# A change to a kernel

A Trainium2 kernel in Tile. Each change is traced through the code before it is run; then its result is given, and at the end why.

## The inputs

From the reference program:

~~~python
D_MODEL = 2048
BATCH = 1
SEQ = 256
DEPTH = 1
CHUNK = 64
Q_BLOCK = 128
NORM_EPS = 1e-6
ROPE_THETA = 10000.0
MASK_VALUE = -1e30
HG_HEADS = 4
HG_DK = 128
HG_DV = 128
HG_WIDTH = HG_HEADS * HG_DV
SB_HEADS = 6
SB_DH = 128
SB_WIDTH = SB_HEADS * SB_DH
MLA_HEADS = 6
MLA_NOPE = 128
MLA_ROPE = 64
MLA_V = 128
MLA_Q_RANK = 512
MLA_KV_RANK = 256
MLA_WIDTH = MLA_HEADS * MLA_V
MIX_WIDTH = HG_WIDTH + SB_WIDTH + MLA_WIDTH
IN_SIZES = (HG_HEADS * HG_DK, HG_HEADS * HG_DK, HG_WIDTH, HG_WIDTH,
            SB_WIDTH, SB_WIDTH, SB_WIDTH, MLA_Q_RANK, MLA_KV_RANK + MLA_ROPE)
IN_COLS = 4 * HG_WIDTH + 3 * SB_WIDTH + MLA_Q_RANK + MLA_KV_RANK + MLA_ROPE
D_FF = ((8 * D_MODEL + 3 * 256 - 1) // (3 * 256)) * 256
kernel_name = 'hybrid_hgrn2_stickbreak_mla_block'
_first_inputs = setup_inputs
_narrow_inputs = setup_inputs
~~~

The reference program's inputs, by name, type and shape:

~~~text
x: float32 [1, 256, 2048]
positions: int32 [1, 256]
attn_norm_g: float32 [1, 2048]
w_in: float32 [1, 2048, 5184]
hg_lower_bounds: float32 [1, 512]
hg_norm_g: float32 [1, 512]
sb_norm_g: float32 [1, 768]
mla_q_norm_g: float32 [1, 512]
mla_w_uq: float32 [1, 512, 1152]
mla_kv_norm_g: float32 [1, 256]
mla_w_ukv: float32 [1, 256, 1536]
mla_out_norm_g: float32 [1, 768]
w_o: float32 [1, 2048, 2048]
ffn_norm_g: float32 [1, 2048]
w_gate: float32 [1, 2048, 5632]
w_up: float32 [1, 2048, 5632]
w_down: float32 [1, 5632, 2048]
final_norm_g: float32 [2048]
~~~

## The kernel

This version passes the check below. Parts that the changes do not touch are left out, as marked.

~~~python
import math
from contextlib import ExitStack
import numpy as np
import concourse.bass as bass
import concourse.tile as tile
from concourse import mybir
F32 = mybir.dt.float32
F32R = mybir.dt.float32r
I32 = mybir.dt.int32
AF = mybir.ActivationFunctionType
ALU = mybir.AluOpType
AX = mybir.AxisListType
P = 128
D = 2048
S = 256
DFF = 5632
EPS = 1e-6
LEVELS = (64, 32, 16, 8, 4, 2, 1)
C_HQ, C_HF, C_HI, C_HG = 0, 512, 1024, 1536
C_SQ, C_SK, C_SV, C_CQ, C_CKV = 2048, 2816, 3584, 4352, 4864
G_ATTN, G_FFN, G_HG, G_SB, G_MLA, G_QN, G_KVN, G_END = 0, 16, 32, 36, 42, 48, 52, 54
K_ID, K_T, K_NU, K_NO, K_PM, K_ONE, K_FR, K_END = 0, 128, 256, 384, 512, 640, 641, 642
def _turn_parts():
    from fractions import Fraction
    two_pi = Fraction("6.28318530717958647692528676655900576839433879875021164194988918461563281257")
    rest, parts = 1 / two_pi, []
    for _ in range(5):
        e = math.floor(math.log2(abs(float(rest))))
        unit = Fraction(2) ** (e - 11)
        part = round(rest / unit) * unit
        parts.append(float(part))
        rest -= part
# ... lines 33 to 38 stand in the diff
    nc = tc.nc
    pe, act, dve, pool, sp = nc.tensor, nc.scalar, nc.vector, nc.gpsimd, nc.sync
    dbg = dbg or {}
    es = ExitStack()
    cons = es.enter_context(tc.tile_pool(name="cons", bufs=1))
    slabp = es.enter_context(tc.tile_pool(name="slabp", bufs=4))
    actp = es.enter_context(tc.tile_pool(name="actp", bufs=16))
    resid = es.enter_context(tc.tile_pool(name="resid", bufs=1))
    small = es.enter_context(tc.tile_pool(name="small", bufs=1))
    psA = es.enter_context(tc.tile_pool(name="psA", bufs=4, space=bass.MemoryType.PSUM))
    psM = es.enter_context(tc.tile_pool(name="psM", bufs=4, space=bass.MemoryType.PSUM))
    uid = [0]
    def nm(s):
        uid[0] += 1
        return f"{s}_{uid[0]}"
    def acc_tile():
        return [psA.tile([P, 512], F32, name=nm("acc"), tag="acc") for _ in range(2)]
    def bank():
        return psM.tile([P, 512], F32, name=nm("bank"), tag="bank")
    def act_tile():
        return actp.tile([P, 2, 2, 256], F32R, name=nm("at"), tag="at")
    def sm(n, tag="sm", bufs=24):
        return small.tile([P, n], F32, name=nm(tag), tag=tag, bufs=bufs)
    def tt(o, a, b, op):
        dve.tensor_tensor(o, a, b, op=op)
    def stt(o, a, s, b, op0, op1):
        dve.scalar_tensor_tensor(o, a, s, b, op0=op0, op1=op1)
    def ts(o, a, s1, op0, s2=None, op1=None):
        if op1 is None:
            dve.tensor_scalar(o, a, s1, None, op0=op0)
        else:
            dve.tensor_scalar(o, a, s1, s2, op0=op0, op1=op1)
    ahead = [0]
    def split_w(w, r0, c0, n, pieces=1):
        raw = slabp.tile([P, 2, 512], F32, name=nm("raw"), tag="raw", bufs=4)
        with tc.high_priority(offset=ahead[0]):
            hi = slabp.tile([P, 2, 512], F32R, name=nm("hi"), tag="hi")
            lo = slabp.tile([P, 2, 512], F32R, name=nm("lo"), tag="lo")
            wv = w[r0:r0 + 2 * P, c0:c0 + n].rearrange("(t p) c -> p t c", p=P)
            for j in range(pieces):
                js = slice(j * 2 // pieces, (j + 1) * 2 // pieces)
                sp.dma_start(raw[:, js, :n], wv[:, js, :])
            for j in range(pieces):
                js = slice(j * 2 // pieces, (j + 1) * 2 // pieces)
                act.copy(hi[:, js, :n], raw[:, js, :n])
                tt(lo[:, js, :n], raw[:, js, :n], hi[:, js, :n].bitcast(F32), ALU.subtract)
# ... lines 85 to 90 stand in the diff
            for j in range(2):
                o = acc[b][:, :n]
                ah = at[:, 0, j, b * P:(b + 1) * P]
                al = at[:, 1, j, b * P:(b + 1) * P]
                pe.matmul(o, lhsT=ah, rhs=hi[:, j, :n], start=start and j == 0, stop=False)
                pe.matmul(o, lhsT=ah, rhs=lo[:, j, :n], start=False, stop=False)
                pe.matmul(o, lhsT=al, rhs=hi[:, j, :n], start=False, stop=stop and j == 1)
    def split_act(dst, j, src, g):
        act.activation(dst[:, 0, j, :], src, AF.Copy, scale=g)
        stt(dst[:, 1, j, :], src, g, dst[:, 0, j, :].bitcast(F32), ALU.mult, ALU.subtract)
    def ptt(o, a, b, op):
        pool.tensor_tensor(o, a, b, op=op)
    def pts(o, a, s1, op0, s2=None, op1=None):
        if op1 is None:
            pool.tensor_scalar(o, a, s1, None, op0=op0)
        else:
            pool.tensor_scalar(o, a, s1, s2, op0=op0, op1=op1)
    expo = cons.tile([P, 8], F32, name="expo")
    pool.memset(expo, -0.5)
    def rsqrt_mean(ss, n, cols):
        v = sm(cols)
        ts(v, ss, 1.0 / n, ALU.mult, EPS, ALU.add)
        r = sm(cols)
        pool.tensor_tensor(r, v, expo[:, :cols], op=ALU.pow)
        return r
    gcol = cons.tile([P, G_END], F32, name="gcol")
    sp.dma_start(gcol, gains)
    def gc(base, i):
        return gcol[:, base + i:base + i + 1]
    mix = tc.tile_pool(name="mix", bufs=1)
    mp = mix.__enter__()
    def big(tag, shape=(P, 2, 512), dt=F32, bufs=1):
        return mp.tile(list(shape), dt, name=nm(tag), tag=tag, bufs=bufs)
    K = cons.tile([P, K_END], F32, name="cst")
    M = cons.tile([P, len(LEVELS) * 64], I32, name="msk")
    xts = []
    r1ps = bank()
    sqs = big("scx", (P, 2, 256))
    def load_x(i):
        raw = big(("L1", "L2", "L3", "L4", "L5", "L6", "L7", "L0")[i], (P, 2, 256))
        sp.dma_start(raw, xT[i * 256:(i + 1) * 256, :].rearrange("(t p) n -> p t n", p=P))
        at = act_tile()
        for j in range(2):
            split_act(at, j, raw[:, j, :], gc(G_ATTN, 2 * i + j))
        xts.append((at, raw))
    def sumsq_x(i):
        raw = xts[i][1]
        if i == 0:
            act.activation(sqs, raw, AF.Square)
            return
        sq = big("on", (P, 2, 256), bufs=2)
        act.activation(sq, raw, AF.Square)
        pool.tensor_tensor(sqs, sqs, sq, op=ALU.add)
        if i == 7:
            for b in range(2):
                for j in range(2):
                    pe.matmul(r1ps[:, b:b + 1], lhsT=sqs[:, j, b * P:(b + 1) * P], rhs=K[:, K_ONE:K_ONE + 1],
                              start=(j == 0), stop=(j == 1))
    def proj_in(c0, n, hook=None):
        acc = acc_tile()
        for i in range(8):
            if hook:
                hook(i)
            gemm_slab(acc, w_in, i * 256, c0, n, xts[i][0], i == 0, i == 7, 2 if hook and i == 0 else 1)
        return acc
    def transpose4(src, dst=None):
        ps = bank()
        for j, row in enumerate(src):
            for b, s in enumerate(row):
                pe.transpose(ps[:, j * 256 + b * P: j * 256 + (b + 1) * P], s, K[:, K_ID:K_ID + P])
        return ps
    act.preload_act_table_set(LOGEXP)
    lb = big("qk2", (P, 512), bufs=2)
    oml = big("qk2", (P, 512), bufs=2)
    def lower_bounds():
        lt = big("sq", (P, 512), bufs=2)
        sp.dma_start(lb, lbraw.partition_broadcast(P))
        tt(lb, lb, lb, ALU.subtract)
        act.activation(lt, lb, AF.Exp)
        act.activation(lt, lt, AF.Ln)
        tt(lb, lb, lt, ALU.subtract)
        act.activation(lb, lb, AF.Exp)
        tt(lb, lb, lb, ALU.subtract)
        ts(oml, lb, -1.0, ALU.mult, 1.0, ALU.add)
    def first_hook(i):
        load_x(i)
        if i == 3:
            lower_bounds()
        if i == 5:
            sp.dma_start(K, cst)
        if i >= 1:
            sumsq_x(i - 1)
    acc = proj_in(C_HF, 512, first_hook)
    ahead[0] = AHEAD
    sumsq_x(7)
    ss1 = sm(2)
    act.copy(ss1, r1ps[:, 0:2])
    r1 = rsqrt_mean(ss1, D, 2)
    nr1 = sm(2, "nr1", 1)
    ts(nr1, r1, -1.0, ALU.mult)
    rq1 = sm(2, "rq1", 1)
    ts(rq1, r1, 128.0 ** -0.5, ALU.mult)
    sp.dma_start(M, msk)
    def rt(i):
        return resid.tile([P, 2, 512], F32, name=nm("R"), tag=f"R{i}")
    posi = big("sA", (P, 256), bufs=6).bitcast(I32)
    sp.dma_start(posi, pos.partition_broadcast(P))
# ... lines 198 to 207 stand in the diff
    pool.memset(turn, 0.0)
    tmp0 = big("sA", (P, 256), bufs=6)
    tmp1 = big("sA", (P, 256), bufs=6)
    for src, cnt in ((angh, 5), (angl, 4)):
        for k in range(cnt):
            pts(tmp0, src, TURN[k], ALU.mult, MAGIC, ALU.add)
            pts(tmp0, tmp0, -MAGIC, ALU.add)
            pts(tmp1, src, TURN[k], ALU.mult)
            ptt(tmp1, tmp1, tmp0, ALU.subtract)
            ptt(turn, turn, tmp1, ALU.add)
            pts(tmp0, turn, MAGIC, ALU.add, -MAGIC, ALU.add)
            ptt(turn, turn, tmp0, ALU.subtract)
    pts(fr[:, 0, :], turn, 0.25, ALU.add)
    pts(tmp0, fr[:, 0, :], MAGIC, ALU.add, -MAGIC, ALU.add)
    ptt(fr[:, 0, :], fr[:, 0, :], tmp0, ALU.subtract)
    pts(fr, fr, 0.49999994, ALU.min, -0.49999994, ALU.max)
    f = rt(0)
    kn = big("L0")
    for b in range(2):
        act.activation(f[:, b, :], acc[b], AF.Sigmoid, scale=r1[:, b:b + 1])
        act.activation(kn[:, b, :], acc[b], AF.Sigmoid, scale=nr1[:, b:b + 1])
    tc.keep_in_program_order(act.preload_act_table_set(LOGEXP))
    omlb = oml.unsqueeze(1).broadcast_to([P, 2, 512])
# ... lines 231 to 237 stand in the diff
    act.activation(la, la, AF.Ln)
    ts(lc, f, 2.0 ** 60, ALU.mult, 1.0, ALU.min)
# ... lines 240 to 287 stand in the diff
        tt(e0, ref, g0, ALU.subtract)
        if m == 64:
            act.activation(e0, e0, AF.Exp)
            act.activation(e1, g1, AF.Exp)
        else:
            tt(e1, g1, ref, ALU.subtract)
            act.activation(E, E, AF.Exp)
        k0, _ = halves(kT, m)
        _, q1 = halves(qT, m)
# ... lines 297 to 332 stand in the diff
        act.activation(hv[:, b, :], acc[b], AF.Copy, scale=r1[:, b:b + 1])
    def finish(po, g0, rS=None, gate=None):
        po = po.rearrange("p (b h v) -> p (b h) v", b=2, h=2)
        sq = big("sq", (P, 512), bufs=2).rearrange("p (r v) -> p r v", r=4)
        act.activation(sq, po, AF.Square)
        ss = sm(4)
        dve.tensor_reduce(ss, sq, axis=AX.X, op=ALU.add)
        if rS is not None:
            tt(ss, ss, rS, ALU.mult)
            tt(ss, ss, rS, ALU.mult)
        r = rsqrt_mean(ss, P, 4)
        if rS is not None:
            r2 = sm(4)
            tt(r2, r, rS, ALU.mult)
            r = r2
        on = big("on", (P, 512), bufs=2).rearrange("p (r v) -> p r v", r=4)
        tt(on, po, r.unsqueeze(2).broadcast_to([P, 4, P]), ALU.mult)
# ... lines 350 to 366 stand in the diff
                h = 2 * hp + j
                o = po[:, b * 256 + j * P: b * 256 + (j + 1) * P]
# ... lines 369 to 375 stand in the diff
    for b in range(2):
        act.activation(cq[:, b, :], acc[b], AF.Copy, scale=r1[:, b:b + 1])
        junk = big("sq", (P, 512), bufs=2)
        act.activation(junk, cq[:, b, :], AF.Square, accum_out=ssq[:, b:b + 1])
    rq = rsqrt_mean(ssq, 512, 2)
# ... lines 381 to 394 stand in the diff
        dve.tensor_copy(ckv[:, b, 320:384], ckv[:, b, 256:320])
        junk = big("sq", (P, 512), bufs=2)
        act.activation(junk[:, 0:256], ckv[:, b, 0:256], AF.Square, accum_out=sskv[:, b:b + 1])
# ... lines 398 to 411 stand in the diff
        hl = [split_w(w, i * 256, c0, n * P) for i in range(len(ats))]
# ... lines 413 to 466 stand in the diff
        for b in range(2):
            for j in range(2):
                h = 2 * pair + j
                g, hh = divmod(h, 3)
                v = sqk["v", g]
                A = sbA[h]
                cs = slice(hh * P, (hh + 1) * P)
                o = po[:, b * 256 + j * P: b * 256 + (j + 1) * P]
# ... lines 475 to 486 stand in the diff
            for j in range(2):
                pe.matmul(ps[:, j * 256:(j + 1) * 256], lhsT=K[:, K_PM:K_PM + P], rhs=rope[:, 2 * i + j, :], start=True, stop=True)
            sw.append(ps)
        for i in range(2):
            t = big("sq", (P, 2, 256), bufs=2)
            tt(t, sw[i].rearrange("p (a n) -> p a n", a=2), sinb.broadcast_to([P, 2, 256]), ALU.mult)
# ... lines 493 to 515 stand in the diff
                tsl = slice(tb * P, (tb + 1) * P)
                o = s[:, c0:c0 + ns]
                pe.matmul(o, lhsT=qnT[g][:, hh, tsl], rhs=knT[g][:, hh, 0:ns], start=True, stop=False)
                pe.matmul(o, lhsT=rope[bp, h // 2, tsl], rhs=rope[bp, 3, 0:ns], start=False, stop=True)
            dve.memset(s[0:64, 64:128], -1e30)
            dve.memset(s[0:64, 320:384], -1e30)
            mx = sm(2)
# ... lines 523 to 536 stand in the diff
            pe.matmul(o, lhsT=pT[:, P:256], rhs=mv[g][:, 0, cs], start=True, stop=False)
# ... lines 538 to 592 stand in the diff
    for g in range(2, 4):
        a = acc_tile()
        wo_part(a, g, early, True, False)
        wo_part(a, g, finalk, False, True)
        wo_end(a, g)
    if "x2" in dbg:
        for g in range(4):
            sp.dma_start(dbg["x2"][:, g * 512:(g + 1) * 512].rearrange("(b p) c -> p b c", p=P), x2[g])
# ... lines 601 to 621 stand in the diff
            at = act_tile() if n < 8 else late.tile([P, 2, 2, 256], F32R, name=nm("ht"), tag="ht", bufs=14)
# ... lines 623 to 629 stand in the diff
    for g in range(4):
        a = acc_tile()
        held = 4 if g == 3 else 0
        for k in range(22 - held):
            gemm_slab(a, w_down, k * 256, g * 512, 512, hid[k], k == 0, k == 21)
        hl = [split_w(w_down, k * 256, g * 512, 512) for k in range(22 - held, 22)]
        for b in range(2):
            for i, k in enumerate(range(22 - held, 22)):
                gemm_mm(a, hl[i], 512, hid[k], False, k == 21, (b,))
        t = x2[g]
        for b in range(2):
            tt(t[:, b, :], t[:, b, :], a[b], ALU.add)
            junk = late.tile([P, 512], F32, name=nm("junk"), tag="junk", bufs=1)
            act.activation(junk, t[:, b, :], AF.Square, accum_out=ss3[:, 2 * g + b:2 * g + b + 1])
            tt(t[:, b, :], t[:, b, :], gf[:, g * 512:(g + 1) * 512], ALU.mult)
    for b in range(2):
        ssum = sm(1)
        dve.tensor_reduce(ssum, ss3.rearrange("p (g b) -> p b g", b=2)[:, b, :], axis=AX.X, op=ALU.add)
        r3 = rsqrt_mean(ssum, D, 1)
        for g in (3, 0, 1, 2):
            o = x2[g][:, b, :]
            if g % 2:
                ts(o, o, r3, ALU.mult)
            else:
                act.activation(o, o, AF.Copy, scale=r3)
            sp.dma_start(out[b * P:(b + 1) * P, g * 512:(g + 1) * 512], o)
    es.close()
def _constants():
    i = np.arange(P)
    cst = np.zeros((P, K_END), np.float32)
    cst[:, K_ID:K_ID + P] = np.eye(P)
    cst[:, K_T:K_T + P] = (i[:, None] <= i[None, :]) & (i[:, None] // 64 == i[None, :] // 64)
    cst[:, K_NU:K_NU + P] = -(i[:, None] >= i[None, :]).astype(np.float32)
    cst[:, K_NO:K_NO + P] = -1.0
    for p in range(P):
        if p % 64 < 32:
            cst[p + 32, K_PM + p] = -1.0
        else:
            cst[p - 32, K_PM + p] = 1.0
    cst[:, K_ONE] = 1.0
    cst[:, K_FR] = (10000.0 ** (-np.arange(0, 64, 2) / 64)).astype(np.float32)[i % 32]
    msk = np.zeros((P, len(LEVELS), 64), np.int32)
    for li, m in enumerate(LEVELS):
        j = np.arange(64)
        t = (j // m) * 2 * m + m + j % m
        msk[:, li, :] = (i[:, None] // (2 * m) == t[None, :] // (2 * m)) & (i[:, None] % (2 * m) < m)
    return cst, msk.reshape(P, -1)
def arrays_of(inputs):
    g = lambda n: np.asarray(inputs[n])
    asc = np.ascontiguousarray
    col = lambda n: g(n).reshape(-1, P).T
    gains = np.concatenate([col(n) for n in ("attn_norm_g", "ffn_norm_g", "hg_norm_g", "sb_norm_g", "mla_out_norm_g",
                                             "mla_q_norm_g", "mla_kv_norm_g")], axis=1)
    uq = g("mla_w_uq")[0].reshape(512, 6, 192)
    uq = np.concatenate([uq[:, :, :128].reshape(512, 768), uq[:, :, 128:].reshape(512, 384)], axis=1)
    ukv = g("mla_w_ukv")[0].reshape(256, 6, 2, 128).transpose(0, 2, 1, 3).reshape(256, 1536)
    cst, msk = _constants()
    x = g("x")[0]
    return {
        "x": asc(x), "xT": asc(x.T), "pos": asc(g("positions")[0]), "gains": asc(gains), "fgain": asc(g("final_norm_g")),
        "lbraw": asc(g("hg_lower_bounds")[0]), "w_in": asc(g("w_in")[0]), "w_uq": asc(uq), "w_ukv": asc(ukv),
        "w_o": asc(g("w_o")[0]), "w_gate": asc(g("w_gate")[0]), "w_up": asc(g("w_up")[0]), "w_down": asc(g("w_down")[0]),
# ... lines 692 to 704 left out
~~~

## The check

Each version is built for the chip and then run in the instruction-level simulator with its race detector on. The run must end, and the outputs must be finite and agree with the reference within bounds. A version can fail by a data race, a semaphore race, a deadlock, NaN or inf, wrong values, a read of memory that it has not written, or a refusal by the build. The simulator fills memory that was never written with NaN and refuses most reads of bytes that still belong to an earlier tile. Tile gives a tile its slot at its first write; tiles of one tag take their slots in the order in which the code first writes them, while other ready work may be reordered; a deadlock over slots is found when the kernel is built.

## Change 1, to the kernel above

~~~diff
--- before.py
+++ after.py
@@ -33,6 +33,8 @@
     return parts
 TURN = _turn_parts()
 AHEAD = 400
+WIDTH = 2
+SABBUFS = 3
 MAGIC = 12582912.0
 LOGEXP = "natural_log_exp_and_others"
 def build(tc, x, xT, pos, gains, fgain, lbraw, w_in, w_uq, w_ukv, w_o, w_gate, w_up, w_down, cst, msk, out, dbg=None):
@@ -85,6 +87,16 @@
         return hi, lo
     def gemm_slab(acc, w, r0, c0, n, at, start, stop, pieces=1):
         gemm_mm(acc, split_w(w, r0, c0, n, pieces), n, at, start, stop)
+        tick()
+    tasks = []
+    spawn = tasks.append
+    def tick():
+        for t in tasks[:WIDTH]:
+            if next(t, tasks) is tasks:
+                tasks.remove(t)
+    def flush():
+        while tasks:
+            tick()
     def gemm_mm(acc, hilo, n, at, start, stop, bs=(0, 1)):
         hi, lo = hilo
         for b in bs:
@@ -198,10 +210,10 @@
     ang = big("sA", (P, 256), bufs=6)
     tc.keep_in_program_order(pool.tensor_copy(ang, posi))
     pts(ang, ang, K[:, K_FR:K_FR + 1], ALU.mult)
-    angh = big("spl", (P, 256), F32R, bufs=2)
+    angh = big("spl", (P, 256), F32R, bufs=SABBUFS)
     act.copy(angh, ang)
     angh = angh.bitcast(F32)
-    angl = big("spl", (P, 256), bufs=2)
+    angl = big("spl", (P, 256), bufs=SABBUFS)
     ptt(angl, ang, angh, ALU.subtract)
     fr = big("cs", (P, 2, 256))
     turn = fr[:, 1, :]
@@ -231,7 +243,6 @@
     lbb = lb.unsqueeze(1).broadcast_to([P, 2, 512])
     tt(f, f, omlb, ALU.mult)
     tt(f, f, lbb, ALU.add)
-    tt(kn, kn, omlb, ALU.mult)
     la = rt(1)
     lc = rt(2)
     ts(la, f, 2.0 ** -60, ALU.max)
@@ -240,48 +251,41 @@
     ts(lc, lc, 2.0 ** -64, ALU.max)
     act.activation(lc, lc, AF.Ln)
     tt(la, la, lc, ALU.add)
+    tt(kn, kn, omlb, ALU.mult)
     gT = big("L1", (P, 4, 256))
     kT = big("L2", (P, 4, 256))
-    for hp in range(2):
-        ps = bank()
-        for j in range(2):
-            h = 2 * hp + j
-            for b in range(2):
-                pe.matmul(ps[:, j * 256 + b * P: j * 256 + (b + 1) * P], lhsT=la[:, b, h * P:(h + 1) * P],
-                          rhs=K[:, K_T:K_T + P], start=True, stop=True)
-        act.copy(gT[:, 2 * hp:2 * hp + 2, :], ps.rearrange("p (h n) -> p h n", h=2))
-        ps = transpose4([[kn[:, b, (2 * hp + j) * P:(2 * hp + j + 1) * P] for b in range(2)] for j in range(2)])
-        act.copy(kT[:, 2 * hp:2 * hp + 2, :], ps.rearrange("p (h n) -> p h n", h=2))
+    def natural_T(dst, src, hp):
+        ps = transpose4([[src[:, b, (2 * hp + j) * P:(2 * hp + j + 1) * P] for b in range(2)] for j in range(2)])
+        act.copy(dst[:, 2 * hp:2 * hp + 2, :], ps.rearrange("p (h n) -> p h n", h=2))
+    def hg_decay():
+        yield
+        yield
+        yield
+        for hp in range(2):
+            ps = bank()
+            for j in range(2):
+                h = 2 * hp + j
+                for b in range(2):
+                    pe.matmul(ps[:, j * 256 + b * P: j * 256 + (b + 1) * P], lhsT=la[:, b, h * P:(h + 1) * P],
+                              rhs=K[:, K_T:K_T + P], start=True, stop=True)
+            act.copy(gT[:, 2 * hp:2 * hp + 2, :], ps.rearrange("p (h n) -> p h n", h=2))
+            natural_T(kT, kn, hp)
+    spawn(hg_decay())
     acc = proj_in(C_HQ, 512)
     qn = big("L3")
     qT = big("L4", (P, 4, 256))
     for b in range(2):
         act.activation(qn[:, b, :], acc[b], AF.Copy, scale=r1[:, b:b + 1])
-    for hp in range(2):
-        ps = transpose4([[qn[:, b, (2 * hp + j) * P:(2 * hp + j + 1) * P] for b in range(2)] for j in range(2)])
-        act.copy(qT[:, 2 * hp:2 * hp + 2, :], ps.rearrange("p (h n) -> p h n", h=2))
-    qk = rt(3)
-    tt(qk, qn, kn, ALU.mult)
-    dg = sm(8, "dg", 1)
-    for b in range(2):
-        dve.tensor_reduce(dg.rearrange("p (h b) -> p b h", b=2)[:, b, :], qk[:, b, :].rearrange("p (h k) -> p h k", h=4),
-                          axis=AX.X, op=ALU.add)
-    sc = big("L5", (P, 8, P))
-    tt(sc, K[:, K_ID:K_ID + P].unsqueeze(1).broadcast_to([P, 8, P]),
-       dg.unsqueeze(2).broadcast_to([P, 8, P]), ALU.mult)
     def halves(t, m):
         v = t.rearrange("p h (n two m) -> p (h n) two m", two=2, m=m)
         return v[:, :, 0, :], v[:, :, 1, :]
-    X64 = None
-    for li, m in enumerate(LEVELS):
+    sc = big("L5", (P, 8, P))
+    scx = big("scx", (P, 4, 128))
+    def level_parts(li):
+        m = LEVELS[li]
         n = 1024 // (2 * m)
-        E = rt(li % 2 if li else 0).rearrange("p a (h n) -> p (a h) n", n=256)
-        X = rt(3) if li == 0 else rt(2) if li % 2 else big("L6")
-        if li:
-            X = X.rearrange("p a (h n) -> p (a h) n", n=256)
-        else:
-            X = X.rearrange("p a (h n) -> p (a h) n", n=256)
-            X64 = X
+        E = rt(li % 2).rearrange("p a (h n) -> p (a h) n", n=256)
+        X = (rt(3) if li == 0 else rt(2) if li % 2 else big("L6")).rearrange("p a (h n) -> p (a h) n", n=256)
         g0, g1 = halves(gT, m)
         e0, e1 = halves(E, m)
         ref = g0[:, :, m - 1:m].broadcast_to([P, n, m])
@@ -297,36 +301,63 @@
         x0, x1 = halves(X, m)
         tt(x0, e0, k0, ALU.mult)
         tt(x1, e1, q1, ALU.mult)
+        return X
+    def level_scores(li, X):
+        m = LEVELS[li]
         ps = bank()
         for h in range(4):
             for b in range(2):
                 hb = 2 * h + b
-                xb = X[:, h, b * P:(b + 1) * P]
                 _, xr = halves(X[:, h:h + 1, b * P:(b + 1) * P], m)
-                pe.matmul(ps[:, hb * 64:(hb + 1) * 64], lhsT=xb, rhs=xr, start=True, stop=True)
+                pe.matmul(ps[:, hb * 64:(hb + 1) * 64], lhsT=X[:, h, b * P:(b + 1) * P], rhs=xr, start=True, stop=True)
         nb = 64 // m
         dve.copy_predicated(
             sc.rearrange("p hb (n two m) -> p hb n two m", two=2, m=m)[:, :, :, 1, :],
             M[:, li * 64:(li + 1) * 64].rearrange("p (n m) -> p n m", m=m).unsqueeze(1).broadcast_to([P, 8, nb, m]),
             ps.rearrange("p (hb n m) -> p hb n m", n=nb, m=m))
-    eg = sm(8, "eg", 1)
-    act.activation(eg.rearrange("p (h c) -> p h c", c=2), gT[:, :, 127:192:64], AF.Exp)
-    egv = eg.rearrange("p (h c) -> p h c", c=2)
-    ec = big("ec", (P, 4, 128))
-    tt(ec[:, :, 0:64], gT[:, :, 127:128].broadcast_to([P, 4, 64]), gT[:, :, 64:128], ALU.subtract)
-    act.activation(ec[:, :, 0:64], ec[:, :, 0:64], AF.Exp)
-    act.activation(ec[:, :, 64:128], gT[:, :, 128:192], AF.Exp)
-    kc = big("kc", (P, 4, 128))
-    qc = big("qc", (P, 4, 128))
-    tt(kc[:, :, 0:64], X64[:, :, 0:64], egv[:, :, 0:1].broadcast_to([P, 4, 64]), ALU.mult)
-    tt(kc[:, :, 64:128], ec[:, :, 0:64], kT[:, :, 64:128], ALU.mult)
-    tt(qc[:, :, 0:64], ec[:, :, 64:128], qT[:, :, 128:192], ALU.mult)
-    tt(qc[:, :, 64:128], X64[:, :, 192:256], egv[:, :, 1:2].broadcast_to([P, 4, 64]), ALU.mult)
-    ps = bank()
-    for h in range(4):
-        pe.matmul(ps[:, h * P:(h + 1) * P], lhsT=kc[:, h, :], rhs=qc[:, h, :], start=True, stop=True)
-    scx = big("scx", (P, 4, 128))
-    act.copy(scx, ps.rearrange("p (h n) -> p h n", h=4))
+    def cross_parts(X64):
+        eg = sm(8, "eg", 1).rearrange("p (h c) -> p h c", c=2)
+        act.activation(eg, gT[:, :, 127:192:64], AF.Exp)
+        ec = big("ec", (P, 4, 128))
+        tt(ec[:, :, 0:64], gT[:, :, 127:128].broadcast_to([P, 4, 64]), gT[:, :, 64:128], ALU.subtract)
+        act.activation(ec[:, :, 0:64], ec[:, :, 0:64], AF.Exp)
+        act.activation(ec[:, :, 64:128], gT[:, :, 128:192], AF.Exp)
+        kc = big("kc", (P, 4, 128))
+        qc = big("qc", (P, 4, 128))
+        tt(kc[:, :, 0:64], X64[:, :, 0:64], eg[:, :, 0:1].broadcast_to([P, 4, 64]), ALU.mult)
+        tt(kc[:, :, 64:128], ec[:, :, 0:64], kT[:, :, 64:128], ALU.mult)
+        tt(qc[:, :, 0:64], ec[:, :, 64:128], qT[:, :, 128:192], ALU.mult)
+        tt(qc[:, :, 64:128], X64[:, :, 192:256], eg[:, :, 1:2].broadcast_to([P, 4, 64]), ALU.mult)
+        return kc, qc
+    def hg_scores():
+        yield
+        for hp in range(2):
+            natural_T(qT, qn, hp)
+        qk = rt(3)
+        tt(qk, qn, kn, ALU.mult)
+        dg = sm(8, "dg", 1)
+        for b in range(2):
+            dve.tensor_reduce(dg.rearrange("p (h b) -> p b h", b=2)[:, b, :], qk[:, b, :].rearrange("p (h k) -> p h k", h=4),
+                              axis=AX.X, op=ALU.add)
+        tt(sc, K[:, K_ID:K_ID + P].unsqueeze(1).broadcast_to([P, 8, P]),
+           dg.unsqueeze(2).broadcast_to([P, 8, P]), ALU.mult)
+        X = level_parts(0)
+        yield
+        kc, qc = cross_parts(X)
+        yield
+        for li in range(len(LEVELS)):
+            nxt = level_parts(li + 1) if li + 1 < len(LEVELS) else None
+            if li == 1:
+                ps = bank()
+                for h in range(4):
+                    pe.matmul(ps[:, h * P:(h + 1) * P], lhsT=kc[:, h, :], rhs=qc[:, h, :], start=True, stop=True)
+                act.copy(scx, ps.rearrange("p (h n) -> p h n", h=4))
+            level_scores(li, X)
+            X = nxt
+            yield
+            if li % 2:
+                yield
+    spawn(hg_scores())
     acc = proj_in(C_HI, 512)
     hv = big("L7")
     for b in range(2):
@@ -350,17 +381,20 @@
         if gate is not None:
             tt(on.rearrange("p (b h) v -> p b h v", b=2), on.rearrange("p (b h) v -> p b h v", b=2),
                gate.rearrange("p b (h v) -> p b h v", h=2), ALU.mult)
+        return on
+    mixT = {}
+    def deliver(on, k, g0):
         ps = transpose4([[on[:, 2 * b + h, :] for b in range(2)] for h in range(2)])
         at = act_tile()
         for h in range(2):
             split_act(at, h, ps[:, h * 256:(h + 1) * 256], gc(g0, h))
-        return at
+        mixT[k] = at
     acc = proj_in(C_HG, 512)
+    flush()
     hg = big("L3")
     for b in range(2):
         act.activation(hg[:, b, :], acc[b], AF.Silu, scale=r1[:, b:b + 1])
-    mixT = {}
-    for hp in range(2):
+    def hg_out(hp):
         po = bank()
         for b in range(2):
             for j in range(2):
@@ -369,7 +403,12 @@
                 pe.matmul(o, lhsT=sc[:, 2 * h + b, :], rhs=hv[:, b, h * P:(h + 1) * P], start=True, stop=(b == 0))
                 if b == 1:
                     pe.matmul(o, lhsT=scx[:, h, :], rhs=hv[:, 0, h * P:(h + 1) * P], start=False, stop=True)
-        mixT[hp] = finish(po, G_HG + 2 * hp, gate=hg[:, :, hp * 256:(hp + 1) * 256])
+        on = finish(po, G_HG + 2 * hp, gate=hg[:, :, hp * 256:(hp + 1) * 256])
+        yield
+        yield
+        deliver(on, hp, G_HG + 2 * hp)
+    spawn(hg_out(0))
+    spawn(hg_out(1))
     acc = proj_in(C_CQ, 512)
     cq = big("L0")
     ssq = sm(2)
@@ -381,14 +420,19 @@
     for b in range(2):
         ts(cq[:, b, :], cq[:, b, :], rq[:, b:b + 1], ALU.mult)
     cqT = []
-    for i in range(2):
-        ps = transpose4([[cq[:, b, (2 * i + j) * P:(2 * i + j + 1) * P] for b in range(2)] for j in range(2)])
-        at = act_tile()
-        for j in range(2):
-            split_act(at, j, ps[:, j * 256:(j + 1) * 256], gc(G_QN, 2 * i + j))
-        cqT.append(at)
+    def cq_T():
+        yield
+        yield
+        for i in range(2):
+            ps = transpose4([[cq[:, b, (2 * i + j) * P:(2 * i + j + 1) * P] for b in range(2)] for j in range(2)])
+            at = act_tile()
+            for j in range(2):
+                split_act(at, j, ps[:, j * 256:(j + 1) * 256], gc(G_QN, 2 * i + j))
+            cqT.append(at)
+    spawn(cq_T())
     acc = proj_in(C_CKV, 320)
-    ckv = big("ckv", (P, 2, 384))
+    flush()
+    ckv = rt(3)[:, :, 0:384]
     sskv = sm(2)
     for b in range(2):
         act.activation(ckv[:, b, 0:320], acc[b][:, 0:320], AF.Copy, scale=r1[:, b:b + 1])
@@ -398,14 +442,9 @@
     rkv = rsqrt_mean(sskv, 256, 2)
     for b in range(2):
         ts(ckv[:, b, 0:256], ckv[:, b, 0:256], rkv[:, b:b + 1], ALU.mult)
-    ps = transpose4([[ckv[:, b, j * P:(j + 1) * P] for b in range(2)] for j in range(2)])
-    ckvT = act_tile()
-    for j in range(2):
-        split_act(ckvT, j, ps[:, j * 256:(j + 1) * 256], gc(G_KVN, j))
     rope = big("L6", (P, 4, 256))
-    ps = transpose4([[ckv[:, b, 256:384] for b in range(2)]])
-    act.copy(rope[:, 3, :], ps[:, 0:256])
     tc.keep_in_program_order(act.activation(fr, fr, AF.Sin, scale=6.2831845))
+    tc.keep_in_program_order(act.preload_act_table_set(LOGEXP))
     cosb = fr[:, 0:1, :]
     sinb = fr[:, 1:2, :]
     def up_T(w, c0, ats, dst, n):
@@ -413,54 +452,52 @@
         a = [t.rearrange("p (c n) -> p c n", n=256) for t in acc_tile()]
         last = 2 * len(ats) - 1
         for h in range(n):
+            o = a[h // 2][:, h % 2, :]
+            ws = slice(h * P, (h + 1) * P)
             for i, at in enumerate(ats):
                 hi, lo = hl[i]
                 for j in range(2):
-                    ws = slice(h * P, (h + 1) * P)
-                    pe.matmul(a[h // 2][:, h % 2, :], lhsT=hi[:, j, ws], rhs=at[:, 0, j, :], start=(2 * i + j == 0), stop=False)
-                    pe.matmul(a[h // 2][:, h % 2, :], lhsT=hi[:, j, ws], rhs=at[:, 1, j, :], start=False, stop=False)
-                    pe.matmul(a[h // 2][:, h % 2, :], lhsT=lo[:, j, ws], rhs=at[:, 0, j, :], start=False, stop=(2 * i + j == last))
-        act.copy(dst[:, 0:2, :], a[0])
+                    pe.matmul(o, lhsT=hi[:, j, ws], rhs=at[:, 0, j, :], start=(2 * i + j == 0), stop=False)
+                    pe.matmul(o, lhsT=hi[:, j, ws], rhs=at[:, 1, j, :], start=False, stop=False)
+                    pe.matmul(o, lhsT=lo[:, j, ws], rhs=at[:, 0, j, :], start=False, stop=(2 * i + j == last))
+        act.copy(dst[:, 0:2, :], a[0].rearrange("p c n -> p (c n)"))
         act.copy(dst[:, 2:3, :], a[1][:, 0:1, :])
     sqk = {}
-    def sb_qk(g):
-        for nme, c0, r in (("q", C_SQ, rq1), ("k", C_SK, r1)):
-            a = proj_in(c0 + g * 384, 384)
-            t = rt(2 * g + (nme == "k"))[:, :, 0:384]
-            for b in range(2):
-                act.activation(t[:, b, :], a[b][:, :384], AF.Copy, scale=r[:, b:b + 1])
-            sqk[nme, g] = t
-    def sb_v(g):
-        a = proj_in(C_SV + g * 384, 384)
-        t = big(("L0", "L4")[g], (P, 2, 384))
-        for b in range(2):
-            act.activation(t[:, b, :], a[b][:, :384], AF.Copy, scale=r1[:, b:b + 1])
-        sqk["v", g] = t
     sbA = {}
+    def sb_proj(nme, g):
+        c0, r = {"q": (C_SQ, rq1), "k": (C_SK, r1), "v": (C_SV, r1)}[nme]
+        a = proj_in(c0 + g * 384, 384)
+        t = big(("L0", "L4")[g], (P, 2, 384)) if nme == "v" else rt(2 * g + (nme == "k"))[:, :, 0:384]
+        for b in range(2):
+            act.activation(t[:, b, :], a[b][:, :384], AF.Copy, scale=r[:, b:b + 1])
+        sqk[nme, g] = t
+    def select_diag(t):
+        v = t.rearrange("p (c n) -> p c n", n=P)[:, 0:3:2, :]
+        pool.affine_select(v, v, pattern=[[0, 2], [1, P]], compare_op=ALU.is_gt, fill=0.0, base=0, channel_multiplier=-1)
     def sb_scores(h):
         g, hh = divmod(h, 3)
         cs = slice(hh * P, (hh + 1) * P)
         ps = transpose4([[sqk[nme, g][:, b, cs] for b in range(2)] for nme in "qk"])
         qk2 = big("qk2", (P, 2, 256), bufs=2)
         act.copy(qk2, ps.rearrange("p (a n) -> p a n", a=2))
+        yield
         z = bank()
         pe.matmul(z[:, 0:256], lhsT=qk2[:, 1, 0:P], rhs=qk2[:, 0, :], start=True, stop=False, skip_group_check=True)
         pe.matmul(z[:, 256:384], lhsT=qk2[:, 1, P:256], rhs=qk2[:, 0, P:256], start=False, stop=False, skip_group_check=True)
-        ab = big("sab", (P, 384), bufs=2)
+        ab = big("sab", (P, 384), bufs=SABBUFS)
         act.activation(ab, z[:, 0:384], AF.Abs)
         act.activation(ab, ab, AF.Exp, scale=-1.0)
         act.activation(ab, ab, AF.Ln, bias=1.0)
-        spl = big("spl", (P, 384), bufs=2)
+        spl = big("spl", (P, 384), bufs=SABBUFS)
         stt(spl, z[:, 0:384], 0.0, ab, ALU.max, ALU.add)
-        dgv = spl.rearrange("p (c n) -> p c n", n=P)[:, 0:3:2, :]
-        pool.affine_select(dgv, dgv, pattern=[[0, 2], [1, P]], compare_op=ALU.is_gt, fill=0.0, base=0, channel_multiplier=-1)
-        pe.matmul(z[:, 0:256], lhsT=K[:, K_NU:K_NU + P], rhs=spl[:, 0:256], start=False, stop=False, skip_group_check=True)
-        pe.matmul(z[:, 256:384], lhsT=K[:, K_NU:K_NU + P], rhs=spl[:, 256:384], start=False, stop=True, skip_group_check=True)
+        select_diag(spl)
+        yield
+        yield
+        pe.matmul(z[:, 0:384], lhsT=K[:, K_NU:K_NU + P], rhs=spl, start=False, stop=False, skip_group_check=True)
         pe.matmul(z[:, 128:256], lhsT=K[:, K_NO:K_NO + P], rhs=spl[:, 256:384], start=False, stop=True, skip_group_check=True)
         A = big("sA", (P, 384), bufs=6)
         act.activation(A, z[:, 0:384], AF.Exp)
-        dga = A.rearrange("p (c n) -> p c n", n=P)[:, 0:3:2, :]
-        pool.affine_select(dga, dga, pattern=[[0, 2], [1, P]], compare_op=ALU.is_gt, fill=0.0, base=0, channel_multiplier=-1)
+        select_diag(A)
         sbA[h] = A
     def sb_out(pair):
         po = bank()
@@ -475,12 +512,24 @@
                 pe.matmul(o, lhsT=A[:, b * P:(b + 1) * P], rhs=v[:, 0, cs], start=True, stop=(b == 0))
                 if b == 1:
                     pe.matmul(o, lhsT=A[:, 256:384], rhs=v[:, 1, cs], start=False, stop=True)
-        mixT[2 + pair] = finish(po, G_SB + 2 * pair)
+        on = finish(po, G_SB + 2 * pair)
+        yield
+        yield
+        deliver(on, 2 + pair, G_SB + 2 * pair)
     qnT = [big("L2", (P, 3, 256)), big("L1", (P, 3, 256))]
     knT = [big("L4", (P, 3, 256)), big("L5", (P, 3, 256))]
     mv = [big("L7", (P, 2, 384)), big("L3", (P, 2, 384))]
-    def mla_q():
+    ckvT = act_tile()
+    def mla_proj():
+        yield
+        ps = transpose4([[ckv[:, b, j * P:(j + 1) * P] for b in range(2)] for j in range(2)])
+        for j in range(2):
+            split_act(ckvT, j, ps[:, j * 256:(j + 1) * 256], gc(G_KVN, j))
+        ps = transpose4([[ckv[:, b, 256:384] for b in range(2)]])
+        act.copy(rope[:, 3, :], ps[:, 0:256])
         up_T(w_uq, 768, cqT, rope[:, 0:3, :], 3)
+        yield
+        yield
         sw = []
         for i in range(2):
             ps = bank()
@@ -493,23 +542,22 @@
             rv = rope[:, 2 * i:2 * i + 2, :]
             tt(rv, rv, cosb.broadcast_to([P, 2, 256]), ALU.mult)
             tt(rv, rv, t, ALU.add)
-        up_T(w_uq, 0, cqT, qnT[0], 3)
-        up_T(w_uq, 384, cqT, qnT[1], 3)
-    def mla_kv():
-        up_T(w_ukv, 0, [ckvT], knT[0], 3)
-        up_T(w_ukv, 384, [ckvT], knT[1], 3)
         for g in range(2):
+            yield
+            up_T(w_uq, g * 384, cqT, qnT[g], 3)
+        for g in range(2):
+            yield
+            up_T(w_ukv, g * 384, [ckvT], knT[g], 3)
             a = acc_tile()
-            gemm_slab(a, w_ukv, 0, 768 + g * 384, 384, ckvT, True, True)
+            gemm_mm(a, split_w(w_ukv, 0, 768 + g * 384, 384), 384, ckvT, True, True)
             for b in range(2):
                 act.copy(mv[g][:, b, :], a[b][:, 0:384])
     scale = 192.0 ** -0.5
     def mla_pair(pair):
-        po = bank()
         S4 = sm(4)
-        for j in range(2):
-            h = 2 * pair + j
-            g, hh = divmod(h, 3)
+        heads = [(2 * pair + j, *divmod(2 * pair + j, 3)) for j in range(2)]
+        pr = []
+        for j, (h, g, hh) in enumerate(heads):
             bp = slice(64 * (h % 2), 64 * (h % 2) + 64)
             s = bank()
             for c0, tb, ns in ((0, 0, 128), (128, 1, 256)):
@@ -523,14 +571,24 @@
             dve.tensor_reduce(mx[:, 0:1], s[:, 0:128], axis=AX.X, op=ALU.max)
             dve.tensor_reduce(mx[:, 1:2], s[:, 128:384], axis=AX.X, op=ALU.max)
             ts(mx, mx, -scale, ALU.mult)
-            p = big("sab", (P, 384), bufs=2)
+            p = big("sab", (P, 384), bufs=SABBUFS)
             act.activation(p[:, 0:128], s[:, 0:128], AF.Exp, bias=mx[:, 0:1], scale=scale, accum_out=S4[:, j:j + 1])
             act.activation(p[:, 128:384], s[:, 128:384], AF.Exp, bias=mx[:, 1:2], scale=scale, accum_out=S4[:, 2 + j:3 + j])
+            pr.append(p)
+        yield
+        yield
+        pTs = []
+        for p in pr:
             ps = bank()
             for i in range(3):
                 pe.transpose(ps[:, i * P:(i + 1) * P], p[:, i * P:(i + 1) * P], K[:, K_ID:K_ID + P])
-            pT = big("spl", (P, 384), bufs=2)
+            pT = big("spl", (P, 384), bufs=SABBUFS)
             act.copy(pT, ps[:, 0:384])
+            pTs.append(pT)
+        yield
+        po = bank()
+        for j, (h, g, hh) in enumerate(heads):
+            pT = pTs[j]
             cs = slice(hh * P, (hh + 1) * P)
             pe.matmul(po[:, j * P:(j + 1) * P], lhsT=pT[:, 0:P], rhs=mv[g][:, 0, cs], start=True, stop=True)
             o = po[:, 256 + j * P:256 + (j + 1) * P]
@@ -538,55 +596,64 @@
             pe.matmul(o, lhsT=pT[:, 256:384], rhs=mv[g][:, 1, cs], start=False, stop=True)
         rS = sm(4)
         dve.reciprocal(rS, S4)
-        mixT[5 + pair] = finish(po, G_MLA + 2 * pair, rS=rS)
-    tc.keep_in_program_order(act.preload_act_table_set(LOGEXP))
-    sb_qk(0)
-    mla_q()
-    mla_kv()
-    for h in range(3):
-        sb_scores(h)
-    for p in range(3):
-        mla_pair(p)
-    sb_qk(1)
+        on = finish(po, G_MLA + 2 * pair, rS=rS)
+        yield
+        yield
+        deliver(on, 5 + pair, G_MLA + 2 * pair)
+    spawn(mla_proj())
+    sb_proj("q", 0)
+    sb_proj("k", 0)
+    flush()
+    for i in range(3):
+        spawn(sb_scores(i))
+        spawn(mla_pair(i))
+    sb_proj("q", 1)
+    sb_proj("k", 1)
     for h in range(3, 6):
-        sb_scores(h)
-    sb_v(0)
-    sb_out(0)
-    sb_v(1)
-    sb_out(1)
-    sb_out(2)
-    if "mixT" in dbg:
-        for i in range(8):
-            sp.dma_start(dbg["mixT"][i], mixT[i].bitcast(F32))
-    mix.__exit__(None, None, None)
-    late = es.enter_context(tc.tile_pool(name="late", bufs=2))
+        spawn(sb_scores(h))
+    sb_proj("v", 0)
+    flush()
+    spawn(sb_out(0))
+    sb_proj("v", 1)
+    flush()
+    spawn(sb_out(1))
+    spawn(sb_out(2))
     x2 = []
     for g in range(4):
         t = rt(g)
         sp.dma_start(t, x[:, g * 512:(g + 1) * 512].rearrange("(b p) c -> p b c", p=P))
         x2.append(t)
-    x2T = []
+    x2T = {}
     ss2 = sm(8, "ss2", 1)
     early = (0, 1, 5, 6, 7)
     finalk = (2, 3, 4)
     def wo_part(a, g, ks, first, last):
         for i, k in enumerate(ks):
             gemm_slab(a, w_o, k * 256, g * 512, 512, mixT[k], first and i == 0, last and i == len(ks) - 1)
+    accs = [acc_tile(), acc_tile()]
+    for g in range(2):
+        wo_part(accs[g], g, early, True, False)
+    flush()
+    if "mixT" in dbg:
+        for i in range(8):
+            sp.dma_start(dbg["mixT"][i], mixT[i].bitcast(F32))
+    mix.__exit__(None, None, None)
+    late = es.enter_context(tc.tile_pool(name="late", bufs=2))
     def wo_end(a, g):
         t = x2[g]
         for b in range(2):
             tt(t[:, b, :], t[:, b, :], a[b], ALU.add)
             junk = late.tile([P, 512], F32, name=nm("junk"), tag="junk", bufs=1)
             act.activation(junk, t[:, b, :], AF.Square, accum_out=ss2[:, 2 * g + b:2 * g + b + 1])
-        for i in range(2):
-            ps = transpose4([[t[:, b, (2 * i + j) * P:(2 * i + j + 1) * P] for b in range(2)] for j in range(2)])
-            at = act_tile()
-            for j in range(2):
-                split_act(at, j, ps[:, j * 256:(j + 1) * 256], gc(G_FFN, 4 * g + 2 * i + j))
-            x2T.append(at)
-    accs = [acc_tile(), acc_tile()]
-    for g in range(2):
-        wo_part(accs[g], g, early, True, False)
+        def turn_x2():
+            yield
+            for i in range(2):
+                ps = transpose4([[t[:, b, (2 * i + j) * P:(2 * i + j + 1) * P] for b in range(2)] for j in range(2)])
+                at = act_tile()
+                for j in range(2):
+                    split_act(at, j, ps[:, j * 256:(j + 1) * 256], gc(G_FFN, 4 * g + 2 * i + j))
+                x2T[2 * g + i] = at
+        spawn(turn_x2())
     for g in range(2):
         wo_part(accs[g], g, finalk, False, True)
         wo_end(accs[g], g)
@@ -601,21 +668,14 @@
     ssum = sm(2)
     dve.tensor_reduce(ssum, ss2.rearrange("p (g b) -> p b g", b=2), axis=AX.X, op=ALU.add)
     r2 = rsqrt_mean(ssum, D, 2)
-    hid = []
+    hid = {}
     def ff(w, c0):
         a = acc_tile()
         for i in range(8):
             gemm_slab(a, w, i * 256, c0, 512, x2T[i], i == 0, i == 7)
         return a
-    for g in range(11):
-        a = ff(w_gate, g * 512)
-        sg = late.tile([P, 2, 512], F32, name=nm("sg"), tag="sg", bufs=1)
-        for b in range(2):
-            act.activation(sg[:, b, :], a[b], AF.Silu, scale=r2[:, b:b + 1])
-        a = ff(w_up, g * 512)
-        hh = late.tile([P, 2, 512], F32, name=nm("hh"), tag="hh", bufs=1)
-        for b in range(2):
-            stt(hh[:, b, :], a[b], r2[:, b:b + 1], sg[:, b, :], ALU.mult, ALU.mult)
+    def turn_hid(g, hh):
+        yield
         for i in range(2):
             ps = transpose4([[hh[:, b, (2 * i + j) * P:(2 * i + j + 1) * P] for b in range(2)] for j in range(2)])
             n = 2 * g + i
@@ -623,7 +683,17 @@
             pv = ps.rearrange("p (j n) -> p j n", j=2)
             act.copy(at[:, 0, :, :], pv)
             tt(at[:, 1, :, :], pv, at[:, 0, :, :].bitcast(F32), ALU.subtract)
-            hid.append(at)
+            hid[n] = at
+    for g in range(11):
+        a = ff(w_gate, g * 512)
+        sg = late.tile([P, 2, 512], F32, name=nm("sg"), tag="sg", bufs=1)
+        for b in range(2):
+            act.activation(sg[:, b, :], a[b], AF.Silu, scale=r2[:, b:b + 1])
+        a = ff(w_up, g * 512)
+        hh = late.tile([P, 2, 512], F32, name=nm("hh"), tag="hh", bufs=1)
+        for b in range(2):
+            stt(hh[:, b, :], a[b], r2[:, b:b + 1], sg[:, b, :], ALU.mult, ALU.mult)
+        spawn(turn_hid(g, hh))
     gf = late.tile([P, D], F32, name="gf", bufs=1)
     sp.dma_start(gf, fgain.partition_broadcast(P))
     ss3 = sm(8, "ss3", 1)
~~~

### Trace

1. Hunks in diff order.
 - Constants `WIDTH = 2`, `SABBUFS = 3`.
 - `gemm_slab` ends with `tick()`; `tasks`, `spawn`, `tick`, `flush` are new.
 - Tag `spl` goes from 2 to 3 slots.
 - `tt(kn, kn, omlb, ALU.mult)` moves below the `la` sum.
 - The HGRN2 part becomes generators `hg_decay`, `hg_scores`, `hg_out`. They touch, among others, tags L0 to L7, R0 to R3, `kc`, `qc`, `ec`, `scx` and PSUM tag `bank`.
 - `cq_T` becomes a task; `ckv` moves from its own tag to `rt(3)`.
 - The log/exp preload moves up behind Sin.
 - `up_T` hoists `o`, `ws` and changes the source of its first copy.
 - `sb_scores`, `sb_out`, `mla_proj`, `mla_pair` become tasks; two `K_NU` matmuls become one of 384 columns; tag `sab` goes to 3.
 - The x reload and early `w_o` work move before `mix.__exit__`.
 - `turn_x2` and `turn_hid` are deferred; `x2T` and `hid` become dicts.

2. Scheduler. `for t in tasks[:WIDTH]` iterates over a copy, so `tasks.remove(t)` skips nobody. `next(t, tasks) is tasks` is true only at exhaustion, since the yields give None. No task calls `gemm_slab` (`mla_proj` uses `gemm_mm`), so a running generator is never re-entered.

3. `hg_decay`: three bare yields, body on tick 4 of 8 in `proj_in(C_HQ)`. It writes gT and kT before `hg_scores` exists. The moved `kn` product precedes the spawn, so `natural_T(kT, kn, hp)` reads the scaled kn.

4. `hg_scores` over C_HI: tick 2 does qT, dg, sc and level 0; tick 3 `cross_parts`; tick 4 parts 1 and scores 0; tick 5 parts 2, the kc/qc matmuls and scores 1. Could a later X overwrite an earlier one? X is R3 (0), R2 (1), L6 (2), R2 (3), L6 (4), R2 (5), L6 (6). Parts 3 are emitted after `level_scores(1, X)`, the last reader of the earlier R2; parts 4 likewise follow scores 2. E alternates R0 and R1, and R1's `la` was last read by the tick 4 matmuls. The task has ended by the `flush()` after C_HG, before `hg = big("L3")` replaces qn.

5. `hg_out(0)` and `hg_out(1)`: both make `on` on tick 1 (tag `on`, 2 slots) and deliver on tick 3. Two holders, two slots. `cq_T` completes in C_CKV, and `flush()` precedes its consumers. `ckv` in R3 follows X of level 0; the next R3 tile is `k`,1, written after `mla_proj` has read ckv.

6. `mla_proj` inside `sb_proj("q", 0)`: tick 2 transposes and the rope `up_T`, tick 4 rotation, ticks 5 and 6 q, ticks 7 and 8 kv. PSUM tag `acc` has four slots: two held by the projection, two by `up_T`, which are read out before the next `up_T` takes them. Within a bank the h loop is outermost, so a later `start` never lands inside an open group.

7. Slots `sab` and `spl`. Queue s0,m0,s1,m1,s2,m2.
 - Tick 1: m0 writes two p.
 - Tick 2: s0 writes ab, so `sab` holds 3; s0 writes spl, so `spl` holds 1.
 - Tick 3: m0 transposes both p and writes two pT, so `spl` holds 3.
 - Tick 4: s0 reads spl and ends; m0 reads the pT.
 - Tick 6: m0 ends, and s1 writes ab and spl.
 - Tick 7: m1 writes two p.
 - In the `k`,1 projection: tick 1 m1 writes two pT, tick 2 reads them before s2 writes its spl; m2 starts on tick 5.
 Two mla_pair tasks never hold p together on these ticks, since each ends before the next one starts. Three slots suffice.

8. PSUM tag `bank`, 4 slots: z lives from step 2 to step 4 of a score task. The other task adds at most two banks at once (`s` for two heads). In the sb-only stretch, z of s3 is read by `act.activation(A, ...)` before s4's z opens. No cycle follows.

9. The merged matmul: `z[:, 0:256]` has `start=True`, which by the Trainium skill's PSUM page clears the bits of the whole bank on those quadrants. Columns 256:384 are then overwritten, and their bits set. `z[:, 0:384]` with `start=False` adds to all of them, as the two earlier matmuls did; 384 columns fit one bank.

10. Space in `mix`: one extra slot each of `sab` and `spl` is 2 × 1536 = 3072 bytes; the removed `ckv` tag was 2·384·4 = 3072. Net zero.

11. Tag `at`, 16 slots: 8 x, mixT 0 and 1, cqT 2, ckvT, mixT 5 to 7 make 16. The 17th, mixT[2], comes after cqT and ckvT have had their last reads in `mla_proj`. At `w_o`, mixT 8 plus x2T 8 is 16.

12. Dict reads. `x2T[6]` and `x2T[7]`: `turn_x2` for g=3 yields on tick 1 of `ff(w_gate, 0)` and stores on tick 2, ahead of i=6. `hid[20]` and `hid[21]` are stored on tick 2 of w_down, ahead of k=20. mixT 2 to 4 exist after the `flush()` before `finalk`. `x2` in R0 to R3 follows the flushed score readers.

13. `up_T`'s copy. `a = [t.rearrange("p (c n) -> p c n", n=256) ...]` makes `a[0]` [128, 2, 256]. The new line is `act.copy(dst[:, 0:2, :], a[0].rearrange("p c n -> p (c n)"))`. The destination is `rope[:, 0:3, :]`, `qnT[g]` or `knT[g]`, so its slice is [128, 2, 256]; the source is now [128, 512]. Is the destination flattened anywhere? Neither line nor callers do so. Counts match, 512 per partition in the same order, so the bytes would land right if only counts mattered. As written, though, an elementwise instruction gets output and input of differing shapes. The next line, `act.copy(dst[:, 2:3, :], a[1][:, 0:1, :])`, keeps equal shapes, as do the kernel's other printed copies, such as `act.copy(qk2, ps.rearrange("p (a n) -> p a n", a=2))` and the explicit `broadcast_to` operands. The Trainium skill does not say whether unequal shapes of equal count are taken.

14. Weighing. Tasks, slots, banks and dict keys close at steps 2 to 12. What stays open is the rank and shape mismatch in `up_T`, met on every build at the first `up_T` call from `mla_proj`, before any schedule exists. A shape check on the two operands would refuse it; a builder that compares only element counts would let it through with right values. The forecast is a refusal by the build, with a pass as the alternative.

Verdict before the run: the build refuses it (chance of passing: 39 in 100).

### Result

The version passed the check.

## Why change 1 passed

A near version was refused by the build:

~~~text
ValueError: Not enough space for pool "mix" with 75 kb per partition, max_allocated=0 in MemoryType.SB. There was 74.375 kb per partition left
  Pool allocated at kernel.py:133
  line 772, in kernel: build(tc, **aps, out=out)
  line 726, in build: es.close()
~~~

From that version to this one:

~~~diff
--- before.py
+++ after.py
@@ -433,5 +433,5 @@
     acc = proj_in(C_CKV, 320)
     flush()
-    ckv = big("ckv", (P, 2, 384))
+    ckv = rt(3)[:, :, 0:384]
     sskv = sm(2)
     for b in range(2):
~~~

The place that decides between the two versions is space in pool `mix`. `SABBUFS = 3` gives `sab` and `spl` one more slot each. A slot is 384 fp32, or 1536 bytes per partition, so the two add 3072 bytes.

The near version kept `ckv = big("ckv", (P, 2, 384))`, a tag of its own of 2·384·4 = 3072 bytes. The message reports 75 kb wanted and 74.375 kb left, 0.625 kb too much. This version writes `ckv = rt(3)[:, :, 0:384]`, a view of the R3 buffer that pool `resid` already holds. The pool falls by 3 KiB to 72 kb, which is also what the old kernel needed with two slots each of `sab` and `spl` and with `ckv`, and 2.375 kb stay free.

The reuse is sound: the level 0 readers of `rt(3)` were issued during `proj_in(C_HI, 512)`, `hg_scores` had ended by the `flush()` after `proj_in(C_HG, 512)`, and Tile orders the new writes after those reads. The deciding rule, that a pool must fit in what is left per partition, comes from the message.

The pass also shows that the build takes `act.copy(dst[:, 0:2, :], a[0].rearrange("p c n -> p (c n)"))` and that the result is right.

On a chip. No chip run of this version is shown, and a pass in the simulator leaves that open.

The trace in hindsight. Step 13 went wrong. It took the [128, 512] source against the [128, 2, 256] destination in `act.copy(dst[:, 0:2, :], a[0].rearrange("p c n -> p (c n)"))` as a likely refusal, with no printed rule that demands equal shapes. Its own finding, 512 elements per partition in the same order, should have weighed more.

The printed code held a hint: `level_scores` matmuls into the flat `ps[:, hb * 64:(hb + 1) * 64]` with `rhs=xr`, a three-dimensional view from `halves`, and the old kernel did the same. That is a matmul and not a ScalarE copy, so it does not prove the case, but it shows that the builder does not ask for equal shapes everywhere.

Step 10 was right: 3072 bytes added, 3072 removed. It closed the real risk, and step 5 the reuse of R3. Step 14 then ranked an unsupported rule above these closed counts.

To carry over. When a change deepens tags in a nearly full pool, add up the bytes gained and the tags moved out before judging the fit. Do not forecast a refusal from operands that differ in shape but agree in element count and order unless a stated rule requires equal shapes.
